# Attention phase: bias bands built from an overlapping profile read plus a reversing matmul, q/k split storage and score matmuls re-laid out, one output-projection tile moved

A Trainium2 kernel in Tile, reviewed for correctness before it was run.

## The reference

~~~python
import math
import jax, jax.numpy as jnp
from jax import lax
import numpy as np
D_MODEL = 1024
BATCH = 1
SEQ = 2048
DEPTH = 1
CHUNK = 64
A_LEFT_CHUNKS = 8
A_BAND = (A_LEFT_CHUNKS + 1) * CHUNK
HEAD_DIM = 64
MIX_WIDTH = D_MODEL
A_HEADS = 8
A_WIDTH = A_HEADS * HEAD_DIM
B_HEADS = 4
B_WIDTH = B_HEADS * 2 * HEAD_DIM
A_MAX_REL = 128
A_REL_SIZE = 2 * A_MAX_REL + 1
T5_BUCKETS = 32
T5_MAX_DIST = 128
D_FF = 2816
CONV_WIDTH = 3
Q_BLOCK = 128
RMS_EPS = 1e-6
IN_COLS = 3 * A_WIDTH + 3 * B_WIDTH
kernel_name = "hybrid_chunked_diff_convffn_trunk"
def rmsnorm(x, g):
    xf = x.astype(jnp.float32)
    y = xf * lax.rsqrt(jnp.mean(xf * xf, axis=-1, keepdims=True) + RMS_EPS)
    return (y * g.astype(jnp.float32)).astype(x.dtype)
def t5_bucket(rel):
    nb = T5_BUCKETS // 2
    ret = jnp.where(rel > 0, nb, 0)
    n = jnp.abs(rel)
    max_exact = nb // 2
    is_small = n < max_exact
    nf = jnp.maximum(n, 1).astype(jnp.float32)
    large = max_exact + (jnp.log(nf / max_exact) / math.log(T5_MAX_DIST / max_exact)
                         * (nb - max_exact)).astype(jnp.int32)
    large = jnp.minimum(large, nb - 1)
    return ret + jnp.where(is_small, n, large)
def chunked_band_attention(q, k, v, rel_table):
    b, s, h, dh = q.shape
    nc = s // CHUNK
    qc = q.reshape(b, nc, CHUNK, h, dh)
    pad = ((0, 0), (A_LEFT_CHUNKS * CHUNK, 0), (0, 0), (0, 0))
    kp = jnp.pad(k, pad).reshape(b, nc + A_LEFT_CHUNKS, CHUNK, h, dh)
    vp = jnp.pad(v, pad).reshape(b, nc + A_LEFT_CHUNKS, CHUNK, h, dh)
    kb = jnp.concatenate([kp[:, j:j + nc] for j in range(A_LEFT_CHUNKS + 1)], axis=2)
    vb = jnp.concatenate([vp[:, j:j + nc] for j in range(A_LEFT_CHUNKS + 1)], axis=2)
    scores = jnp.einsum("bcqhd,bckhd->bhcqk", qc, kb).astype(jnp.float32) * (dh ** -0.5)
    qq = jnp.arange(CHUNK)[:, None]
    m = jnp.arange(A_BAND)[None, :]
    dist = A_LEFT_CHUNKS * CHUNK + qq - m
    idx = jnp.clip(dist, -A_MAX_REL, A_MAX_REL) + A_MAX_REL
    bias = rel_table[:, idx].astype(jnp.float32)
    kpos = (jnp.arange(nc)[:, None] - A_LEFT_CHUNKS) * CHUNK + jnp.arange(A_BAND)[None, :]
    valid = (kpos >= 0)[None, None, :, None, :]
    scores = jnp.where(valid, scores + bias[:, None], -jnp.inf)
    p = jax.nn.softmax(scores, axis=-1).astype(v.dtype)
    o = jnp.einsum("bhcqk,bckhd->bcqhd", p, vb)
    return o.reshape(b, s, h * dh)
def diff_attention(q, k, v, t5_table, lam, subln_g, lam_init):
    b, s = q.shape[0], q.shape[1]
    nblk = s // Q_BLOCK
    qblocks = q.reshape(b, nblk, Q_BLOCK, 2 * B_HEADS, HEAD_DIM).transpose(1, 0, 2, 3, 4)
    kpos = jnp.arange(s)
    kchunk = kpos // CHUNK
    def block(args):
        qblk, i = args
        qpos = i * Q_BLOCK + jnp.arange(Q_BLOCK)
        sc = jnp.einsum("bqhd,bkhd->bhqk", qblk, k).astype(jnp.float32) * (HEAD_DIM ** -0.5)
        bucket = t5_bucket(kpos[None, :] - qpos[:, None])
        bias = jnp.transpose(t5_table[bucket], (2, 0, 1)).astype(jnp.float32)
        allowed = kchunk[None, :] <= (qpos // CHUNK)[:, None]
        sc = jnp.where(allowed, sc + bias, -jnp.inf)
        p = jax.nn.softmax(sc, axis=-1).reshape(b, B_HEADS, 2, Q_BLOCK, s)
        w = p[:, :, 0] - lam * p[:, :, 1]
        return jnp.einsum("bhqk,bkhe->bqhe", w.astype(v.dtype), v)
    o = lax.map(block, (qblocks, jnp.arange(nblk)))
    o = o.transpose(1, 0, 2, 3, 4).reshape(b, s, B_HEADS, 2 * HEAD_DIM)
    o = rmsnorm(o, subln_g) * (1.0 - lam_init)
    return o.reshape(b, s, B_WIDTH)
def causal_dwconv(u, w, bias):
    s = u.shape[1]
    up = jnp.pad(u, ((0, 0), (CONV_WIDTH - 1, 0), (0, 0)))
    out = bias + up[:, 0:s] * w[0]
    for j in range(1, CONV_WIDTH):
        out = out + up[:, j:j + s] * w[j]
    return out
def setup_inputs(seed: int = 0) -> dict:
    key = jax.random.key(seed)
    ks = jax.random.split(key, 20)
    f32 = jnp.float32
    nrm = lambda k, shape, scale: (jax.random.normal(k, shape, f32) * scale)
    return {
        "x": nrm(ks[0], (BATCH, SEQ, D_MODEL), 1.0),
        "attn_norm_g": 1.0 + nrm(ks[1], (DEPTH, D_MODEL), 0.02),
        "w_in": nrm(ks[2], (DEPTH, D_MODEL, IN_COLS), D_MODEL ** -0.5),
        "a_rel_bias": nrm(ks[3], (DEPTH, A_HEADS, A_REL_SIZE), 0.2),
        "t5_bias": nrm(ks[4], (T5_BUCKETS, 2 * B_HEADS), 0.2),
        "lambda_q1": nrm(ks[5], (DEPTH, HEAD_DIM), 0.1),
        "lambda_k1": nrm(ks[6], (DEPTH, HEAD_DIM), 0.1),
        "lambda_q2": nrm(ks[7], (DEPTH, HEAD_DIM), 0.1),
        "lambda_k2": nrm(ks[8], (DEPTH, HEAD_DIM), 0.1),
        "subln_g": 1.0 + nrm(ks[9], (DEPTH, 2 * HEAD_DIM), 0.02),
        "w_out": nrm(ks[10], (DEPTH, MIX_WIDTH, D_MODEL), MIX_WIDTH ** -0.5),
        "ffn_norm_g": 1.0 + nrm(ks[11], (DEPTH, D_MODEL), 0.02),
        "w_up": nrm(ks[12], (DEPTH, D_MODEL, 2 * D_FF), D_MODEL ** -0.5),
        "conv_w": nrm(ks[13], (DEPTH, CONV_WIDTH, 2 * D_FF), CONV_WIDTH ** -0.5),
        "conv_b": nrm(ks[14], (DEPTH, 2 * D_FF), 0.02),
        "w_down": nrm(ks[15], (DEPTH, D_FF, D_MODEL), D_FF ** -0.5),
        "final_norm_g": 1.0 + nrm(ks[16], (D_MODEL,), 0.02),
    }
def reference(x, attn_norm_g, w_in, a_rel_bias, t5_bias, lambda_q1, lambda_k1, lambda_q2,
              lambda_k2, subln_g, w_out, ffn_norm_g, w_up, conv_w, conv_b, w_down, final_norm_g):
    b, s, _ = x.shape
    for l in range(DEPTH):
        h = rmsnorm(x, attn_norm_g[l])
        proj = h @ w_in[l]
        qa, ka, va, qb, kb, vb = jnp.split(proj, 6, axis=-1)
        oa = chunked_band_attention(qa.reshape(b, s, A_HEADS, HEAD_DIM),
                                    ka.reshape(b, s, A_HEADS, HEAD_DIM),
                                    va.reshape(b, s, A_HEADS, HEAD_DIM),
                                    a_rel_bias[l])
        lam_init = 0.8 - 0.6 * math.exp(-0.3 * l)
        lam = (jnp.exp(jnp.sum(lambda_q1[l].astype(jnp.float32) * lambda_k1[l].astype(jnp.float32)))
               - jnp.exp(jnp.sum(lambda_q2[l].astype(jnp.float32) * lambda_k2[l].astype(jnp.float32)))
               + lam_init)
        ob = diff_attention(qb.reshape(b, s, 2 * B_HEADS, HEAD_DIM),
                            kb.reshape(b, s, 2 * B_HEADS, HEAD_DIM),
                            vb.reshape(b, s, B_HEADS, 2 * HEAD_DIM),
                            t5_bias, lam, subln_g[l], lam_init)
        x = x + jnp.concatenate([oa, ob], axis=-1) @ w_out[l]
        h = rmsnorm(x, ffn_norm_g[l])
        u = causal_dwconv(h @ w_up[l], conv_w[l], conv_b[l])
        gate, val = jnp.split(u, 2, axis=-1)
        x = x + (jax.nn.silu(gate) * val) @ w_down[l]
    return rmsnorm(x, final_norm_g)
_drawn_inputs = setup_inputs
def setup_inputs(seed=0):
    import zlib
    import numpy as np
    out = dict(_drawn_inputs(seed))
    spreads = {}
    factors = {'a_rel_bias': 6.279,
     'lambda_q1': 8.0,
     'lambda_k2': 2.745,
     'subln_g': 4.618,
     'ffn_norm_g': 4.076,
     'conv_b': 4.297,
     'final_norm_g': 2.86}
    for name, (base, spread) in spreads.items():
        noise = np.random.default_rng([zlib.crc32(name.encode()), seed]).standard_normal(out[name].shape)
        drawn = base * np.exp(spread * noise) if base else spread * noise
        out[name] = __import__('jax').numpy.asarray(drawn.astype(out[name].dtype))
    for name, factor in factors.items():
        out[name] = (out[name] * factor).astype(out[name].dtype)
    return out
~~~

## The kernel before

This version passed the check below.

Parts that the change does not touch are left out, as marked.

~~~python
from contextlib import ExitStack
import concourse.bass as bass
import concourse.tile as tile
from concourse import bass_isa, mybir
from concourse.masks import make_identity
from concourse._compat import with_exitstack
F16 = mybir.dt.float16
F32 = mybir.dt.float32
I32 = mybir.dt.int32
BF16 = mybir.dt.bfloat16
AF = mybir.ActivationFunctionType
ALU = mybir.AluOpType
AX = mybir.AxisListType
PSUM = bass.MemoryType.PSUM
DRAM = bass.MemoryType.DRAM
P = 128
S = 2048
D = 1024
NC = D // P
NT = S // P
TG = 512
NG = S // TG
DFF = 2816
NB = DFF // P
EPS = 1e-6
NEG = -1.0e38
BIG = -3.0e38
PROF = 383
HP = 1000
HA = 1000
NH2 = 8
LAG = 2
KF = True
Q1 = True
FIRST = "xwxxxw"
WF = False
PT = lambda tg, t: tg < 4
YB = 3
WQ = (2,)
LASTK = 3
MB = 3
T0 = 5
T1 = 10
AT = 0
XP = lambda tg, t: tg > 0
QS = 2.0 ** -19
LN14 = 9.704060527839234
AP = (0,)
BP = lambda i, g: g == 1 and i % 2 == 1
# ... lines 50 to 57 left out
NK = NB // 2
K1S = 9
TERMS = ((0, 0), (0, 1), (1, 0))
@with_exitstack
def kernel_body(
    ctx: ExitStack,
    tc: tile.TileContext,
    x: bass.AP,
    g_attn: bass.AP,
    w_in: bass.AP,
    rel_rev: bass.AP,
    t5_t: bass.AP,
    lams: bass.AP,
    subln: bass.AP,
    w_out: bass.AP,
    g_ffn: bass.AP,
    w_up: bass.AP,
    conv_w: bass.AP,
    conv_b: bass.AP,
    w_down: bass.AP,
    g_fin: bass.AP,
    out: bass.AP,
):
    nc = tc.nc
    V, A = nc.vector, nc.scalar
    const = ctx.enter_context(tc.tile_pool(name="const", bufs=1))
    tiny = ctx.enter_context(tc.tile_pool(name="tiny", bufs=3))
    dram = ctx.enter_context(tc.tile_pool(name="dram", bufs=1, space=DRAM))
    hpool = ctx.enter_context(tc.tile_pool(name="hpool", bufs=4))
    fac = const.tile([P, NC], F32, name="fac")
    nc.gpsimd.memset(fac, 0.0)
    A.activation(fac, fac, AF.Square)
    ident = const.tile([P, P], F32, name="ident")
    make_identity(nc, ident)
    ones = const.tile([P, P], F32, name="ones")
    V.memset(ones, 1.0)
    def pow2_floor(dst, src, least):
        V.tensor_scalar(dst, src, least, None, ALU.max)
        V.tensor_scalar(dst.bitcast(I32), dst.bitcast(I32), 0x7F800000, None, ALU.bitwise_and)
    def rsqrt(dst, ss, n, scale, eps, mul):
        w = tiny.tile([P, 4], F32, name="rs_v", bufs=4)[:, :n]
        y = tiny.tile([P, 4], F32, name="rs_y", bufs=4)[:, :n]
        a = tiny.tile([P, 4], F32, name="rs_a", bufs=4)[:, :n]
        k = 0.5 / (mul * mul)
        V.tensor_scalar(w, ss, scale * k, eps * k, ALU.mult, ALU.add)
        V.tensor_scalar(y.bitcast(I32), w.bitcast(I32), 1, None, ALU.logical_shift_right)
        V.tensor_scalar(y.bitcast(I32), y.bitcast(I32), -1.0, float(0x5F3759DF - 2 ** 22 - 2 ** 31), ALU.mult, ALU.add)
        for it in range(3):
# ... lines 106 to 110 left out
            V.scalar_tensor_tensor(dst if it == 2 else y, a, 1.5, y, ALU.subtract, ALU.mult)
    def split(hi, lo, src, scale):
        A.activation(hi, src, AF.Copy, scale=scale)
        V.scalar_tensor_tensor(lo, src, scale, hi, ALU.mult, ALU.subtract)
    def root_floor(dst, ss, least):
        V.tensor_scalar(dst, ss, least, None, ALU.max)
# ... lines 117 to 119 left out
    def row_squares(raw, gmax, junk):
        ss = tiny.tile([P, 1], F32, name="ws_ss")
        A.activation(junk, raw, AF.Square, scale=gmax, accum_out=ss)
        return ss
    def all_rows(ss, bank):
        m = bank()
        nc.tensor.matmul(m[:, :1], lhsT=ones, rhs=ss, start=True, stop=True)
        return m[:, :1]
    def scale_of(total, f, top, least):
        E = tiny.tile([P, 1], F32, name="ws_E", bufs=8)
        root_floor(E, total, least)
        RE = tiny.tile([P, 1], F32, name="ws_RE", bufs=8)
        V.reciprocal(RE, E)
        gs = tiny.tile([P, 8], F32, name="ws_gs")[:, :f.shape[1]]
        V.tensor_scalar(gs, f, RE, top, ALU.mult, ALU.mult)
        return E, RE, gs
    def norm_scale(r, src, junk):
        ss = tiny.tile([P, 1], F32, name="ss")
        A.activation(junk, src, AF.Square, accum_out=ss)
        rsqrt(r, ss, 1, 1.0 / D, EPS, 1024.0)
    ga = const.tile([P, NC], F32, name="ga")
    nc.sync.dma_start(ga, g_attn)
    gam = const.tile([P, 1], F32, name="gam")
    V.tensor_reduce(gam, ga, AX.X, ALU.max, apply_absolute_value=True)
    gfm = const.tile([P, 1], F32, name="gfm")
    gf = const.tile([P, NC], F32, name="gf")
    sub = const.tile([P, 1], F32, name="sub")
    cw = const.tile([P, 2 * NB, 3], F32, name="cw")
    cb = const.tile([P, 2 * NB], F32, name="cb")
    x1d = dram.tile([NT, P, D], F32, name="x1d")
    oTd = dram.tile([NG, P, 2, NC - 1, 4, P], F16, name="oTd")
    rep = dram.tile([16, P, PROF], F32, name="rep")
    prof = dram.tile([16, PROF], F32, name="prof")
    td = dram.tile([2, 7, TG, 2, TG], F16, name="td")
    wdd = dram.tile([NK, P, 4, 2, 7, P], F16, name="wdd")
    gd = dram.tile([NB, P, S], F32, name="gd")
    nlam = const.tile([P, 1], F32, name="nlam")
    lnk = const.tile([P, 1], F32, name="lnk")
    ea = const.tile([P, NB], F32, name="ea")
    pw = const.tile([P, NK], F32, name="pw")
    wds = {}
    def wd_factor(kb, m):
        V.tensor_reduce(m[:, 0:1], m, AX.X, ALU.max)
        pow2_floor(pw[:, kb:kb + 1], m[:, 0:1], 2.0 ** -60)
        wds[kb] = tiny.tile([P, 1], F32, name="wd_sc", bufs=2)
        V.reciprocal(wds[kb], pw[:, kb:kb + 1])
        V.tensor_scalar(wds[kb], wds[kb], 2.0 ** 12, None, ALU.mult)
    hT = []
    repf = rep.rearrange("h a b -> h (a b)")
    with ExitStack() as at:
        kv = at.enter_context(tc.tile_pool(name="kv", bufs=8))
        sb = at.enter_context(tc.tile_pool(name="sb", bufs=2))
        wpool = at.enter_context(tc.tile_pool(name="wpool", bufs=1))
        gran = at.enter_context(tc.tile_pool(name="gran", bufs=8))
        ps_mm = at.enter_context(tc.tile_pool(name="ps_mm", bufs=MB, space=PSUM))
        ps_s = at.enter_context(tc.tile_pool(name="ps_s", bufs=7 - MB, space=PSUM))
        ps_o = at.enter_context(tc.tile_pool(name="ps_o", bufs=1, space=PSUM))
        o_bank, o_n = ps_o.tile([P, 4, P], F32, name="o"), [0]
        def bank_a():
            return ps_mm.tile([P, P], F32, name="am", tag="mm")
# ... lines 180 to 182 left out
        def granule(name, n=1024, dt=F32):
            shape = [P, n] if dt == F32 else [P, 2, n]
            return gran.tile(shape, dt, name=name, tag="S", bufs=8)
        def to_h(xt, h, t):
            r = tiny.tile([P, 1], F32, name="tn_r")
            hl = granule("hl", D, F16)
            norm_scale(r, xt, hl.bitcast(F32).rearrange("p a b -> p (a b)"))
            split(hl[:, 0], hl[:, 1], xt, r)
            nc.sync.dma_start_transpose(
                h.rearrange("p a c t -> p (a c) t")[:, :, t * P:(t + 1) * P],
                hl.rearrange("p a b -> p (a b)"))
        def fetch_x(i):
            xt = granule("xt")
            nc.sync.dma_start(xt, x[i * P:(i + 1) * P, :])
            return xt
        def make_h(tg, xts=None):
            h = hpool.tile([P, 2, NC, TG], F16, name="h")
            hT.append(h)
            for t in range(4):
                xt = xts[t] if xts else fetch_x(tg * 4 + t)
                if not PT(tg, t):
                    to_h(xt, h, t)
                    continue
                r = tiny.tile([P, 1], F32, name="tn_r")
                xs = granule("xs")
                norm_scale(r, xt, xs)
                if XP(tg, t):
                    nc.gpsimd.tensor_tensor(xs, xt, r.to_broadcast([P, D]), ALU.mult)
                else:
                    A.activation(xs, xt, AF.Copy, scale=r)
                for half in range(2):
                    T = ps_s.tile([P, 4, P], F32, name="T", tag="s")
                    for j in range(4):
                        c = half * 4 + j
                        nc.tensor.transpose(T[:, j], xs[:, c * P:(c + 1) * P], ident)
                    cs = slice(half * 4, half * 4 + 4)
                    split(h[:, 0, cs, t * P:(t + 1) * P], h[:, 1, cs, t * P:(t + 1) * P], T, 1.0)
        def make_lambda():
            nc.scalar.dma_start(gf, g_ffn)
            V.tensor_reduce(gfm, gf, AX.X, ALU.max, apply_absolute_value=True)
            nc.scalar.dma_start(sub, subln)
            V.tensor_scalar(sub, sub, 0.8 * 2.0 ** -11, None, ALU.mult)
# ... lines 225 to 228 left out
            lv = sb.tile([P, 4, 64], F32, name="lv", tag="osb", bufs=2)
            nc.scalar.dma_start(lv, lams.rearrange("o (a b) -> o a b", a=4).to_broadcast([P, 4, 64]))
            lj = sb.tile([P, 64], F32, name="lj", tag="osb", bufs=2)
            e = tiny.tile([P, 2], F32, name="e", tag="nb")
# ... lines 233 to 236 left out
            lam = tiny.tile([P, 1], F32, name="lam", tag="sc", bufs=3)
# ... lines 238 to 240 left out
            E = tiny.tile([P, 1], F32, name="lamE", tag="nsc", bufs=3)
            V.tensor_tensor(E, nlam, lam, ALU.max)
            V.tensor_scalar(E, E, float(S), 1.0, ALU.mult, ALU.add)
            V.tensor_scalar(E.bitcast(I32), E.bitcast(I32), 23, None, ALU.logical_shift_right)
            V.tensor_scalar(lnk, E.bitcast(I32), -127.0 - 14.0, -LN14 / 14.0, ALU.add, ALU.mult)
        def replicate(h0, rows):
            nc.gpsimd.dma_start(prof[h0:h0 + 8], rows)
            nc.gpsimd.dma_start(rep[h0:h0 + 8].rearrange("h p j -> p h j"),
                                prof[h0:h0 + 8].unsqueeze(0).to_broadcast([P, 8, PROF]))
        def make_profiles():
            rr = sb.tile([8, 257], F32, name="rr", tag="PT", bufs=3)
            nc.gpsimd.dma_start(rr, rel_rev)
            pa = sb.tile([8, PROF], F32, name="pa", tag="HL", bufs=2)
            V.tensor_copy(pa[:, 0:127], rr[:, 0:1].to_broadcast([8, 127]))
            V.tensor_copy(pa[:, 127:PROF], rr[:, 0:256])
            replicate(0, pa)
        def make_profiles_b():
            t5 = sb.tile([8, 32], F32, name="t5", tag="PT", bufs=3)
            nc.gpsimd.dma_start(t5, t5_t)
            pb = sb.tile([8, PROF], F32, name="pb", tag="HL", bufs=2)
            for j0, j1, k in T5_RUNS:
                V.tensor_copy(pb[:, j0:j1], t5[:, k:k + 1].to_broadcast([8, j1 - j0]))
            replicate(8, pb)
        def fetch_w(p, j):
            base = p * P if p < 4 else 1536 + (p - 4) * P
            raw = wpool.tile([P, NC, P], F32, name="wraw", bufs=2)
            nc.sync.dma_start(raw, w_in[:, base + 512 * j: base + 512 * j + P].rearrange("(c p) n -> p c n", p=P))
            return raw
        def scan_w(w, p, j, raw=None):
            raw = raw or fetch_w(p, j)
            hl = wpool.tile([P, 2, NC, P], F16, name="whl", bufs=4)
            ss = row_squares(raw, gam, hl.rearrange("p a c n -> p (a c n)").bitcast(F32)
                             .rearrange("p (c n) -> p c n", c=NC))
            w["raw"][j] = raw, hl, ss
        def load_w(w, j, first=False):
            raw, hl, ss = w["raw"].pop(j)
            E, RE, gs = scale_of(all_rows(ss, bank_a), ga, 2.0 ** 13, 2.0 ** -80)
            if first:
                for c in range(NC):
                    V.tensor_scalar(raw[:, c], raw[:, c], gs[:, c:c + 1], None, ALU.mult)
                A.activation(hl[:, 0], raw, AF.Copy)
                V.tensor_tensor(hl[:, 1], raw, hl[:, 0], ALU.subtract)
            else:
                nc.gpsimd.tensor_tensor(raw, raw, gs.unsqueeze(2).to_broadcast([P, NC, P]), ALU.mult)
                A.activation(hl[:, 0], raw, AF.Copy)
                nc.gpsimd.tensor_tensor(hl[:, 1], raw, hl[:, 0], ALU.subtract)
            w["hl"][j], w["E"][j] = hl, (E, RE)
        def load_bias(w, p):
            (Eq, REq), (Ek, REk), (Ev, _) = (w["E"][j] for j in range(3))
            sc = tiny.tile([P, 1], F32, name="sc", bufs=3)
            V.tensor_scalar(sc, Eq, Ek, 2.0 ** -11, ALU.mult, ALU.mult)
            nsc = tiny.tile([P, 1], F32, name="nsc", bufs=3)
            V.tensor_scalar(nsc, sc, -1.0, None, ALU.mult)
            isc = tiny.tile([P, 1], F32, name="isc", bufs=3)
            V.tensor_scalar(isc, REq, REk, 2.0 ** 11, ALU.mult, ALU.mult)
            w["sc"], w["nsc"] = sc, nsc
            near = kv.tile([P, 2, 256], F32, name="near", bufs=2)
            h0 = 2 * p
            nc.sync.dma_start(
                near, repf[h0:h0 + 2, 127:127 + P * (PROF - 1)]
                .rearrange("h (p m) -> p h m", m=PROF - 1)[:, :, 0:256])
            A.activation(near, near, AF.Copy, scale=isc)
            if p < 4:
                V.tensor_scalar(fac[:, p:p + 1], Ev, 2.0 ** -4, None, ALU.mult)
                far = kv.tile([P, 2, 384], F32, name="far", bufs=1)
                V.tensor_copy(far, near[:, :, 0:1].to_broadcast([P, 2, 384]))
                V.memset(far[64:128, :, 0:64], NEG)
                w["far"] = far
            else:
                u = tiny.tile([P, 1], F32, name="u", bufs=3)
                V.tensor_scalar(u, Ev, 2.0 ** -4, None, ALU.mult)
                w["u"] = u
            V.memset(near[0:64, :, 192:256], NEG)
            w["near"] = near
        def project(ps, hl, h, t0, t1, step):
            n = 0
            for c in range(NC):
                for a, b in TERMS:
                    nc.tensor.matmul(ps, lhsT=hl[:, a, c, :], rhs=h[:, b, c, t0:t1], start=n == 0, stop=n == 3 * NC - 1)
                    n += 1
                    if n % step == 0 and n < 3 * NC:
                        yield
        def proj_k(w, tg):
            ps = ps_mm.tile([P, TG], F32, name="mm")
            yield from project(ps, w["hl"][1], hT[tg], 0, TG, 6)
            ks = w["k"][tg] = kv.tile([P, 2, TG], F16, name="ks")
            with tc.high_priority(offset=HP):
                split(ks[0:64, 0], ks[64:128, 0], ps[0:64], QS)
                split(ks[64:128, 1], ks[0:64, 1], ps[64:128], QS)
            yield
        def proj_v(w, tg):
            ps = ps_mm.tile([P, TG], F32, name="mm")
            yield from project(ps, w["hl"][2], hT[tg], 0, TG, 6)
            vs = w["v"][tg] = kv.tile([P, 2, 4, P], F16, name="vs")
            vt = granule("vt", TG, F16)
            with tc.high_priority(offset=HP):
                split(vt[:, 0], vt[:, 1], ps, QS)
            nc.sync.dma_start_transpose(vs.rearrange("p a t q -> p (a t) q"), vt.rearrange("p a b -> p (a b)"))
            yield
        def proj_v_first(w, tg):
            vs = w["v"][tg] = kv.tile([P, 2, 4, P], F16, name="vs")
            hl, h = w["hl"][2], hT[tg]
            ps = ps_mm.tile([P, 4, P], F32, name="mm")
            for t in range(4):
                n = 0
                for c in range(NC):
                    for a, b in TERMS:
                        nc.tensor.matmul(ps[:, t], lhsT=h[:, a, c, t * P:(t + 1) * P], rhs=hl[:, b, c, :],
                                         start=n == 0, stop=n == 3 * NC - 1)
                        n += 1
            with tc.high_priority(offset=HP):
                split(vs[:, 0], vs[:, 1], ps, QS)
        def proj_q(w, k):
            i0 = w["halves"][k] * 2
            ps = ps_mm.tile([P, 2 * P], F32, name="mq", tag="mm")
            yield from project(ps, w["hl"][0], hT[i0 // 4], i0 % 4 * P, (i0 % 4 + 2) * P, 12)
            qs = w["q"][w["halves"][k]] = kv.tile([P, 2, 2, 2 * P], F16, name="qs", bufs=4)
            with tc.high_priority(offset=HP):
                for hd, (a, b) in enumerate(((0, 64), (64, 128))):
                    split(qs[a:b, hd, 0], qs[a:b, hd, 1], ps[a:b], QS)
            nc.scalar.dma_start(qs[64:128, 0, 0], qs[0:64, 0, 0])
            nc.scalar.dma_start(qs[0:64, 1, 0], qs[64:128, 1, 0])
            yield
        def scores(ps, w, i, k0, k1):
            g = k0 // TG
            ks, kc, qc = w["k"][g], slice(k0 - g * TG, k1 - g * TG), slice(i % 2 * P, (i % 2 + 1) * P)
            qs = w["q"][i // 2]
            for hd in range(2):
                nc.tensor.matmul(ps[hd], lhsT=qs[:, hd, 0, qc], rhs=ks[:, hd, kc], start=True, stop=False)
            for hd, (a, b) in enumerate(((0, 64), (64, 128))):
                nc.tensor.matmul(ps[hd], lhsT=qs[a:b, hd, 1, qc], rhs=ks[a:b, hd, kc], start=False, stop=True)
        ORDER = [4, 5, 0, 6, 1, 7, 2, 3]
        oTl = {}
        def store_oT(c, tg, osb):
            hl = sb.tile([P, 2, TG], F16, name="ohl", bufs=1)
            src = osb.rearrange("p a b -> p (a b)")
            A.activation(hl[:, 0], src, AF.Copy)
            V.tensor_tensor(hl[:, 1], src, hl[:, 0], ALU.subtract)
            last = c == ORDER[-1]
            st = kv.tile([P, 2, 4, P], F16, name="ost_l", tag="vs") if last else \
                sb.tile([P, 2, 4, P], F16, name="ost", bufs=1)
            nc.sync.dma_start_transpose(st.rearrange("p a t q -> p (a t) q"), hl.rearrange("p a b -> p (a b)"))
            if last:
                oTl[tg] = st
                return
            nc.sync.dma_start(oTd[tg, :, :, ORDER.index(c)], st)
        def pieces(k0, k1, cuts):
            at_ = sorted({k0, k1} | {c for c in cuts if k0 < c < k1} | set(range(-(-k0 // TG) * TG, k1, TG)))
            return [(a, b) for a, b in zip(at_[:-1], at_[1:]) if b > a]
        def front_a(w, i):
            W = min(i * P, 512) + P
            k0 = (i + 1) * P - W
            N = min(W, 256)
            F = W - N
            mx = tiny.tile([P, 2, 2], F32, name="mx")
            l = tiny.tile([P, 2], F32, name="l")
            nb = tiny.tile([P, 2], F32, name="nb")
            hl = sb.tile([P, 2, 2, W], F16, name="phl", tag="HL", bufs=2)
            pt = sb.tile([P, 2, 2, W // P, P], F16, name="pt", tag="PT", bufs=3)
            Sm, m = [granule("St", W) for hd in range(2)], [BIG, BIG]
            for part, (a, b) in enumerate(((F, W), (0, F))):
                if a == b:
                    continue
                ps = [ps_s.tile([P, 512], F32, name="s") for hd in range(2)]
                for ka, kb in pieces(k0 + a, k0 + b, ()):
                    scores([p_[:, ka - k0 - a:kb - k0 - a] for p_ in ps], w, i, ka, kb)
                for hd in range(2):
                    bias = w["far"][:, hd, 384 - F:] if part else w["near"][:, hd, 256 - N:]
                    V.tensor_tensor_reduce(Sm[hd][:, a:b], ps[hd][:, :b - a], bias, 1.0, m[hd],
                                           ALU.add, ALU.max, mx[:, hd, part:part + 1])
# ... lines 411 to 413 left out
            for hd in range(2):
                St = Sm[hd]
                A.activation(St, St, AF.Exp, bias=nb[:, hd:hd + 1], scale=w["sc"], accum_out=l[:, hd:hd + 1])
                A.activation(hl[:, 0, hd], St, AF.Copy)
                (nc.gpsimd if hd in AP else V).tensor_tensor(hl[:, 1, hd], St, hl[:, 0, hd], ALU.subtract)
            nc.sync.dma_start_transpose(pt.rearrange("p a h b q -> p (a h b) q"),
                                        hl.rearrange("p a h w -> p (a h w)"))
            rl = tiny.tile([P, 2], F32, name="rl", bufs=6)
            V.reciprocal(rl, l)
            w["P"][i] = pt, rl, k0
        def back_a(w, i):
            pt, rl, k0 = w["P"].pop(i)
            tg, t = i // 4, i % 4
            if tg not in w["o"]:
                w["o"][tg] = sb.tile([P, 4, P], F32, name="osb", bufs=2), 0
# ... lines 429 to 431 left out
            for hd in range(2):
                for b in range(nb_):
                    kt = k0 // P + b
                    vs = w["v"][kt // 4]
                    for k_, (a, c_) in enumerate(TERMS):
                        nc.tensor.matmul(o[:, hd], lhsT=pt[:, a, hd, b], rhs=vs[:, c_, kt % 4, hd * 64:hd * 64 + 64],
                                         start=b == 0 and k_ == 0, stop=b == nb_ - 1 and k_ == 2)
# ... lines 439 to 446 left out
        def front_b(w, i):
            W = (i + 1) * P
            F = W - min(W, 256)
            l = tiny.tile([P, 2, 2], F32, name="lb")
            nb = tiny.tile([P, 2], F32, name="nb")
            gr = [(g0, min(W, g0 + 1024)) for g0 in range(0, W, 1024)]
            Sm = [[granule("St", b - a) for a, b in gr] for hd in range(2)]
            mx, m = tiny.tile([P, 2, 8], F32, name="mxb"), [BIG, BIG]
            for f, (a, b) in enumerate(reversed(pieces(0, W, (F,)))):
                ps = [ps_s.tile([P, 512], F32, name="s") for hd in range(2)]
# ... lines 457 to 474 left out
            rl = tiny.tile([P, 2], F32, name="rl", bufs=6)
            V.reciprocal(rl, l[:, :, 0])
            ratio = tiny.tile([P, 1], F32, name="ratio")
            V.tensor_scalar(ratio, rl[:, 1:2], l[:, 0, 0:1], nlam, ALU.mult, ALU.mult)
            pts = []
            for g, (a, b) in enumerate(gr):
# ... lines 481 to 486 left out
                hl = sb.tile([P, 2, n], F16, name="phl", tag="HL", bufs=2)
                A.activation(hl[:, 0], Sm[0][g], AF.Copy)
                nc.gpsimd.tensor_tensor(hl[:, 1], Sm[0][g], hl[:, 0], ALU.subtract)
                pt = sb.tile([P, 2, n // P, P], F16, name="pt", tag="PT", bufs=3)
# ... lines 491 to 494 left out
        def back_b(w, i):
            pts, rl = w["P"].pop(i)
            tg, t = i // 4, i % 4
            if tg not in w["o"]:
                w["o"][tg] = sb.tile([P, 4, P], F32, name="osb", bufs=2), 0
                w["ssq"][tg] = tiny.tile([P, 4], F32, name="ssq")
            (osb, done), ssq = w["o"][tg], w["ssq"][tg]
            o = o_tile()
            for pt, kt0, n in pts:
                for j in range(n):
                    kt = kt0 + j
                    vs = w["v"][kt // 4]
                    for k_, (a_, c_) in enumerate(TERMS):
                        nc.tensor.matmul(o, lhsT=pt[:, a_, j], rhs=vs[:, c_, kt % 4, :],
                                         start=kt == 0 and k_ == 0, stop=kt == i and k_ == 2)
                    if j % 4 == 3 and kt < i:
                        yield
            V.tensor_scalar(osb[:, t], o, rl[:, 0:1], w["u"], ALU.mult, ALU.mult)
            A.activation(o, osb[:, t], AF.Square, accum_out=ssq[:, t:t + 1])
            w["o"][tg] = osb, done + 1
            if done == 3:
                r = tiny.tile([P, 4], F32, name="rb")
                rsqrt(r, ssq, 4, 1.0 / P, EPS, 2.0 ** 11)
                V.tensor_tensor(osb, osb, r.unsqueeze(2).to_broadcast([P, 4, P]), ALU.mult)
                store_oT(w["p"], tg, osb)
            yield
        wam = const.tile([P, NC], F32, name="wam")
        wo, oinv = [], []
        def scan_wo():
            for c in range(NC):
                raw = wpool.tile([P, D], F32, name="woraw", tag="wraw", bufs=2)
                nc.sync.dma_start(raw, w_out[c * P:(c + 1) * P, :])
                A.activation(raw, raw, AF.Square, accum_out=wam[:, c:c + 1])
        def scan_wd():
            m = tiny.tile([P, 4], F32, name="wd_m", bufs=2)[:, :2]
            for b in range(2):
                raw = wpool.tile([P, D], F32, name="wdfirst", tag="wraw", bufs=2)
                nc.sync.dma_start(raw, w_down[b * P:(b + 1) * P, :])
                V.tensor_reduce(m[:, b:b + 1], raw, AX.X, ALU.max, apply_absolute_value=True)
            wd_factor(0, m)
        def load_wo():
            ss = tiny.tile([P, 1], F32, name="ws_ss")
# ... lines 537 to 540 left out
            iv = const.tile([P, 1], F32, name="oinv")
            V.tensor_scalar(iv, E, 2.0 ** -13, None, ALU.mult)
            oinv.append(iv)
            for c in range(NC):
                if c % 4 == 0:
                    hl = hpool.tile([P, 2, 4, D], F16, name="wohl", tag="h")
                raw = wpool.tile([P, D], F32, name="woraw", tag="wraw", bufs=2)
                nc.sync.dma_start(raw, w_out[c * P:(c + 1) * P, :])
                split(hl[:, 0, c % 4], hl[:, 1, c % 4], raw, gs[:, c:c + 1])
                wo.append(hl[:, :, c % 4])
        def out_proj(pc):
            for t in range(4):
                ss = tiny.tile([P, 2], F32, name="ss2")
                xs = []
                for sd in range(2):
                    i = (2 * pc + sd) * 4 + t
                    oT = wpool.tile([P, 2, NC - 1, P], F16, name="oT", tag="whl", bufs=4)
                    nc.sync.dma_start(oT.rearrange("p a c q -> p (a c) q"),
                                      oTd[2 * pc + sd, :, :, :, t].rearrange("p a c q -> p (a c) q"))
                    lhs = [oT[:, :, c] for c in range(NC - 1)] + [oTl[2 * pc + sd][:, :, t]]
                    xt = sb.tile([P, D], F32, name="x1k", tag="HL", bufs=2) if pc and sd else \
                        wpool.tile([P, D], F32, name="x1", tag="wraw", bufs=2)
                    nc.sync.dma_start(xt, x[i * P:(i + 1) * P, :])
                    ps = [ps_mm.tile([P, TG], F32, name="omm", tag="mm") for n in range(2)]
                    for n in range(2):
                        k = 0
                        for c, oc in enumerate(lhs):
                            for a, b in TERMS:
                                nc.tensor.matmul(ps[n], lhsT=oc[:, a], rhs=wo[ORDER[c]][:, b, n * TG:(n + 1) * TG],
                                                 start=k == 0, stop=k == 3 * NC - 1)
                                k += 1
                                if k % 6 == 0 and k < 3 * NC:
                                    yield
                        xn = xt[:, n * TG:(n + 1) * TG]
                        V.scalar_tensor_tensor(xn, ps[n], oinv[0], xn, ALU.mult, ALU.add)
                        yield
                    nc.gpsimd.dma_start(x1d[i], xt)
                    xn = granule("xn")
                    A.activation(xn, xt, AF.Square, accum_out=ss[:, sd:sd + 1])
                    xs.append((xt, xn))
                r = tiny.tile([P, 2], F32, name="r2")
                rsqrt(r, ss, 2, 1.0 / D, EPS, 256.0)
                for sd, (xt, xn) in enumerate(xs):
                    A.activation(xn, xt, AF.Copy, scale=r[:, sd:sd + 1])
                H = slice(0, TG), slice(TG, D)
                L, R = (xn for _, xn in xs)
                T12, T34 = granule("T12"), granule("T34")
                V.tensor_tensor(T12[:, H[0]], R[:, H[0]], L[:, H[0]], ALU.subtract)
                V.tensor_tensor(T12[:, H[1]], R[:, H[1]], T12[:, H[0]], ALU.subtract)
                nc.gpsimd.tensor_tensor(T34[:, H[0]], R[:, H[1]], R[:, H[0]], ALU.subtract)
                V.tensor_tensor(T34[:, H[1]], L[:, H[1]], T12[:, H[1]], ALU.subtract)
                for op, n, src, eng in ((0, 2, L, nc.gpsimd), (2, 1, R[:, H[1]], V), (3, 2, T12, V), (5, 2, T34, V)):
                    hl = gran.tile([P, n, 2, TG], F16, name="hl", tag="S", bufs=8)
                    s3 = src.rearrange("p (n d) -> p n d", n=n)
                    A.activation(hl[:, :, 0], s3, AF.Copy)
                    eng.tensor_tensor(hl[:, :, 1], s3, hl[:, :, 0], ALU.subtract)
                    nc.sync.dma_start(
                        td[pc, op:op + n, t * P:(t + 1) * P].rearrange("n t a d -> t n (a d)"),
                        hl.rearrange("p n a d -> p n (a d)"))
        def weights(n):
            p = ORDER[n]
            order = list(range(NT)) if p < 4 else [i for a in range(NT // 2) for i in (a, NT - 1 - a)]
            halves = []
            for i in order:
                if i // 2 not in halves:
                    halves.append(i // 2)
            return dict(p=p, order=order, halves=halves, hl={}, E={}, raw={}, k={}, v={}, q={}, P={}, o={}, ssq={})
        def run(unit):
            for _ in unit:
# ... lines 610 to 617 left out
        for tg in range(NG):
            make_h(tg, xts if tg == 0 else None)
            if tg == 0:
                for k, j in enumerate((2, 1, 0)):
                    scan_w(w, ORDER[0], j, raws[k] if k < len(raws) else None)
                    load_w(w, j, (True, KF, Q1)[k])
            proj_v_first(w, tg)
            run(proj_k(w, tg))
# ... lines 626 to 666 left out
        CHUNKS = {NH2 - 2: 32, NH2 - 1: 28}
        UNTIL = {NH2 - 1: 11}
# ... lines 669 to 720 left out
    def down_scale(k1):
        t = tiny.tile([P, NK], F32, name="ds_t", bufs=1)[:, :k1]
        a1 = tiny.tile([P, 1], F32, name="ds_a1", bufs=1)
        a2 = tiny.tile([P, 1], F32, name="ds_a2", bufs=1)
# ... lines 725 to 730 left out
        iv = const.tile([P, 1], F32, name=f"dinv{k1}")
        V.tensor_scalar(iv, a2, 2.0 ** -23, None, ALU.mult)
        V.reciprocal(a1, a2)
        sc = const.tile([P, k1], F32, name=f"gsc{k1}")
        V.tensor_scalar(sc, pw[:, :k1], a1, 2.0 ** 11, ALU.mult, ALU.mult)
        return sc, iv
    tpool = [ctx.enter_context(tc.tile_pool(name=f"tpool{i}", bufs=1, reuse_waits="tile")) for i in range(3)]
    ps_f = ctx.enter_context(tc.tile_pool(name="ps_f", bufs=8, space=PSUM, reuse_waits="tile"))
    def bank_f():
        return ps_f.tile([P, TG], F32, name="am", tag="mm")
    with ExitStack() as fx:
        wr_ = fx.enter_context(tc.tile_pool(name="wr", bufs=1, reuse_waits="tile"))
        wu = [fx.enter_context(tc.tile_pool(name=f"wu{i}", bufs=1, reuse_waits="tile")) for i in range(2)]
        uy = fx.enter_context(tc.tile_pool(name="uy", bufs=1, reuse_waits="tile"))
        def product(ps, hl, pc, wop, top, start=True):
            Tt = T[pc * 7 + top]
            k = 0
# ... lines 748 to 752 left out
        def tmp():
            return uy.tile([P, TG], F32, name="tmp", bufs=4)
        side = [nc.scalar]
        def wd_fetch(kb, c):
            src = w_down[2 * kb * P:2 * (kb + 1) * P, :].rearrange("(b p) (h c n) -> c p b h n", p=P, h=2, n=P)
            raw = uy.tile([P, 2, 2, P], F32, name="wdraw", bufs=2)
# ... lines 759 to 762 left out
        def wd_scan(kb, c, raw):
            if c == 0:
                wdm[kb] = tiny.tile([P, 4], F32, name="wd_m", bufs=2)
            V.tensor_reduce(wdm[kb][:, c:c + 1], raw, AX.XYZ, ALU.max, apply_absolute_value=True)
            if c == 3:
                wd_factor(kb, wdm[kb])
        def hi(dst, src, scale):
            A.activation(dst, src, AF.Copy, scale=scale)
        def lo(dst, src, scale, h):
            V.scalar_tensor_tensor(dst, src, scale, h, ALU.mult, ALU.subtract)
        class Quarter:
            def __init__(self, kb, c):
                self.kb, self.c, self.raw = kb, c, wd_fetch(kb, c)
            def hi1(self):
                self.hl = uy.tile([P, 2, 7, P], F16, name="wdhl", bufs=1)
# ... lines 778 to 794 left out
        class Weights:
            def __init__(self, b):
                self.b = b
                self.gm = tiny.tile([P, 2], F32, name="gm", bufs=4)
                self.edge = [tiny.tile([P, 2], F32, name="edge", bufs=6) for j in range(2)]
            def fetch(self):
                b = self.b
                self.raw = wr_.tile([P, 2, NC, P], F32, name="wuraw", bufs=1)
# ... lines 803 to 806 left out
            def scan(self):
                self.Sx = wr_.tile([P, 4, TG], F32, name="Sx", bufs=1)
# ... lines 809 to 812 left out
            def factors(self):
                E, RE, self.gs = scale_of(self.ss, gf, 2.0 ** 12, 2.0 ** -80)
                inv = tiny.tile([P, 1], F32, name="uinv")
                V.tensor_scalar(inv, E, 2.0 ** -20, None, ALU.mult)
                self.taps = []
                for j in range(2):
                    tp = tiny.tile([P, 3], F32, name="taps", bufs=6)
# ... lines 820 to 833 left out
            def part(self, k, low):
                o0, n, src = self.parts[k]
                if k == 0 and not low:
                    self.hl = wu[self.b % 2].tile([P, 2, 7, TG], F16, name="wuhl")
# ... lines 838 to 842 left out
            def first(self):
                self.fetch()
                self.scan()
                ss = tiny.tile([P, 1], F32, name="ws_a2")
# ... lines 847 to 856 left out
        class Piece:
            def __init__(self, b, pc):
                self.b, self.pc, self.u = b, pc, ups[b]
            def halo(self):
                self.U = [uy.tile([P, D + 2], F32, name="U", bufs=4) for j in range(2)]
# ... lines 862 to 870 left out
            def product(self, s):
                hl, pc = self.u.hl, self.pc
                if s in (0, 1, 2, 3, 5):
                    ps = ps_f.tile([P, TG], F32, name="mm")
# ... lines 875 to 897 left out
            def conv(self, j, tap):
                if tap == 2:
                    Y = uy.tile([P, D], F32, name="Y", bufs=YB)
# ... lines 901 to 907 left out
                else:
                    Y = self.val if j else self.G
# ... lines 910 to 920 left out
            def bounds(self):
# ... lines 922 to 924 left out
                gx = tiny.tile([P, 1], F32, name="gx")
# ... lines 926 to 933 left out
        T = {}
        for k, op in enumerate((0, 4, 5, 3, 1, 6, 2, 7, 11, 12, 10, 8, 13, 9)):
            if k % 2 == 0:
                pool, tag = {2: (tpool[1], "t"), 3: (tpool[2], "t"), 4: (tpool[0], "t")}.get(k // 2, (hpool, "h"))
                slot = pool.tile([P, 2, 2, 4, TG], F16, name="T", tag=tag)
# ... lines 939 to 943 left out
        ET = mybir.EngineType
# ... lines 945 to 1040 left out
    with ExitStack() as dx:
        pools = [dx.enter_context(tc.tile_pool(name=n, bufs=1, reuse_waits="tile"))
# ... lines 1043 to 1049 left out
        for kb in range(NK):
            if kb < 7:
                pool, tag = (hpool, "h") if kb in (0, 1, 5, 6) else (tpool[{2: 0, 3: 2, 4: 1}[kb]], "t")
                slot = pool.tile([P, 8192], F16, name="wd", tag=tag)
                tails.append(slot[:, 7168:].bitcast(F32))
            else:
                slot = wl[kb - 7].tile([P, 7168], F16, name="wd", tag="w")
# ... lines 1057 to 1059 left out
        def load_g(q, kb, scale):
# ... lines 1061 to 1063 left out
            S = tail().rearrange("p (a n) -> p a n", a=4)
# ... lines 1065 to 1068 left out
            g = gops.tile([P, 2, 7, P], F16, name="ghl", bufs=5)
# ... lines 1070 to 1072 left out
        def down(q, k0, k1, scale):
            ps = [ps_f.tile([P, TG], F32, name="mm") for _ in range(7)]
# ... lines 1075 to 1087 left out
            return ps
        def add(xt, ps, iv):
            m1, m6, m7, m5, m4, m2, m3 = ps
            x11, x12, x21, x22 = xt[:, 1, :TG], xt[:, 1, TG:], xt[:, 0, :TG], xt[:, 0, TG:]
# ... lines 1092 to 1105 left out
        for q in range(NT // 2):
# ... lines 1107 to 1111 left out
            xt = xs_.tile([P, 2, D], F32, name="xt", tag="x")
# ... lines 1113 to 1117 left out
            if first:
                fg = jp.tile([P, D], F32, name="fg")
                nc.scalar.dma_start(fg, g_fin.to_broadcast([P, D]))
            H = slice(0, TG), slice(TG, D)
            for sd in (0, 1):
                ss = tiny.tile([P, 2], F32, name="ss")
                for h in range(2):
                    y = jp.tile([P, TG], BF16, name="y", bufs=2)
                    A.activation(y, xt[:, sd, H[h]], AF.Square, accum_out=ss[:, h:h + 1])
                V.tensor_tensor(ss[:, 0:1], ss[:, 0:1], ss[:, 1:2], ALU.add)
                r = tiny.tile([P, 1], F32, name="r_f")
# ... lines 1129 to 1136 left out
def kernel(**inputs):
# ... lines 1138 to 1163 left out
    for name, v in lay.items():
        v = _np.ascontiguousarray(v)
        arrays[f"in_{name}_dram"] = v
        args.append(nc.dram_tensor(f"in_{name}_dram", v.shape, _mybir.dt.from_np(v.dtype), kind="ExternalInput").ap())
    args.append(nc.dram_tensor("out_dram", (S, D), F32, kind="ExternalOutput").ap())
# ... lines 1169 to 1173 left out
~~~

## The change

The change removes the 128-fold DRAM replication of the bias profiles. Each band is now loaded by an overlapping read of `prof`, flipped across partitions by a matmul with the anti-identity `turn`, and scaled on the way out of PSUM. Queries and keys keep hi and lo halves in plain layout for both heads, so two DMA copies per query block and the cross-partition splits disappear, and scores become three 64-row matmuls per head. The space saved in `qs` pays for a dedicated `x1k` tile in the output projection.

~~~diff
--- before.py
+++ after.py
@@ -88,8 +88,12 @@
     nc.gpsimd.memset(fac, 0.0)
     A.activation(fac, fac, AF.Square)
     ident = const.tile([P, P], F32, name="ident")
     make_identity(nc, ident)
+    turn = const.tile([P, P], F32, name="turn")
+    nc.gpsimd.memset(turn, 0.0)
+    nc.gpsimd.affine_select(out=turn, in_=turn, compare_op=ALU.not_equal, fill=1.0, base=1 - P, pattern=[[1, P]],
+                            channel_multiplier=1)
     ones = const.tile([P, P], F32, name="ones")
     V.memset(ones, 1.0)
     def pow2_floor(dst, src, least):
         V.tensor_scalar(dst, src, least, None, ALU.max)
@@ -147,9 +151,8 @@
     cw = const.tile([P, 2 * NB, 3], F32, name="cw")
     cb = const.tile([P, 2 * NB], F32, name="cb")
     x1d = dram.tile([NT, P, D], F32, name="x1d")
     oTd = dram.tile([NG, P, 2, NC - 1, 4, P], F16, name="oTd")
-    rep = dram.tile([16, P, PROF], F32, name="rep")
     prof = dram.tile([16, PROF], F32, name="prof")
     td = dram.tile([2, 7, TG, 2, TG], F16, name="td")
     wdd = dram.tile([NK, P, 4, 2, 7, P], F16, name="wdd")
     gd = dram.tile([NB, P, S], F32, name="gd")
@@ -164,9 +167,8 @@
         wds[kb] = tiny.tile([P, 1], F32, name="wd_sc", bufs=2)
         V.reciprocal(wds[kb], pw[:, kb:kb + 1])
         V.tensor_scalar(wds[kb], wds[kb], 2.0 ** 12, None, ALU.mult)
     hT = []
-    repf = rep.rearrange("h a b -> h (a b)")
     with ExitStack() as at:
         kv = at.enter_context(tc.tile_pool(name="kv", bufs=8))
         sb = at.enter_context(tc.tile_pool(name="sb", bufs=2))
         wpool = at.enter_context(tc.tile_pool(name="wpool", bufs=1))
@@ -242,26 +244,22 @@
             V.tensor_tensor(E, nlam, lam, ALU.max)
             V.tensor_scalar(E, E, float(S), 1.0, ALU.mult, ALU.add)
             V.tensor_scalar(E.bitcast(I32), E.bitcast(I32), 23, None, ALU.logical_shift_right)
             V.tensor_scalar(lnk, E.bitcast(I32), -127.0 - 14.0, -LN14 / 14.0, ALU.add, ALU.mult)
-        def replicate(h0, rows):
-            nc.gpsimd.dma_start(prof[h0:h0 + 8], rows)
-            nc.gpsimd.dma_start(rep[h0:h0 + 8].rearrange("h p j -> p h j"),
-                                prof[h0:h0 + 8].unsqueeze(0).to_broadcast([P, 8, PROF]))
         def make_profiles():
             rr = sb.tile([8, 257], F32, name="rr", tag="PT", bufs=3)
             nc.gpsimd.dma_start(rr, rel_rev)
             pa = sb.tile([8, PROF], F32, name="pa", tag="HL", bufs=2)
             V.tensor_copy(pa[:, 0:127], rr[:, 0:1].to_broadcast([8, 127]))
             V.tensor_copy(pa[:, 127:PROF], rr[:, 0:256])
-            replicate(0, pa)
+            nc.gpsimd.dma_start(prof[0:8], pa)
         def make_profiles_b():
             t5 = sb.tile([8, 32], F32, name="t5", tag="PT", bufs=3)
             nc.gpsimd.dma_start(t5, t5_t)
             pb = sb.tile([8, PROF], F32, name="pb", tag="HL", bufs=2)
             for j0, j1, k in T5_RUNS:
                 V.tensor_copy(pb[:, j0:j1], t5[:, k:k + 1].to_broadcast([8, j1 - j0]))
-            replicate(8, pb)
+            nc.gpsimd.dma_start(prof[8:16], pb)
         def fetch_w(p, j):
             base = p * P if p < 4 else 1536 + (p - 4) * P
             raw = wpool.tile([P, NC, P], F32, name="wraw", bufs=2)
             nc.sync.dma_start(raw, w_in[:, base + 512 * j: base + 512 * j + P].rearrange("(c p) n -> p c n", p=P))
@@ -294,13 +292,15 @@
             isc = tiny.tile([P, 1], F32, name="isc", bufs=3)
             V.tensor_scalar(isc, REq, REk, 2.0 ** 11, ALU.mult, ALU.mult)
             w["sc"], w["nsc"] = sc, nsc
             near = kv.tile([P, 2, 256], F32, name="near", bufs=2)
-            h0 = 2 * p
-            nc.sync.dma_start(
-                near, repf[h0:h0 + 2, 127:127 + P * (PROF - 1)]
-                .rearrange("h (p m) -> p h m", m=PROF - 1)[:, :, 0:256])
-            A.activation(near, near, AF.Copy, scale=isc)
+            rows = granule("rows", 2 * 256)
+            src = prof[2 * p:2 * p + 2, 0:256]
+            nc.sync.dma_start(rows.rearrange("p (h m) -> p h m", h=2),
+                              bass.AP(src.tensor, src.offset, [[1, P], [PROF, 2], [1, 256]]))
+            ps = ps_mm.tile([P, TG], F32, name="turned", tag="mm")
+            nc.tensor.matmul(ps, lhsT=turn, rhs=rows, start=True, stop=True)
+            A.activation(near.rearrange("p h m -> p (h m)"), ps, AF.Copy, scale=isc)
             if p < 4:
                 V.tensor_scalar(fac[:, p:p + 1], Ev, 2.0 ** -4, None, ALU.mult)
                 far = kv.tile([P, 2, 384], F32, name="far", bufs=1)
                 V.tensor_copy(far, near[:, :, 0:1].to_broadcast([P, 2, 384]))
@@ -324,10 +324,9 @@
             ps = ps_mm.tile([P, TG], F32, name="mm")
             yield from project(ps, w["hl"][1], hT[tg], 0, TG, 6)
             ks = w["k"][tg] = kv.tile([P, 2, TG], F16, name="ks")
             with tc.high_priority(offset=HP):
-                split(ks[0:64, 0], ks[64:128, 0], ps[0:64], QS)
-                split(ks[64:128, 1], ks[0:64, 1], ps[64:128], QS)
+                split(ks[:, 0], ks[:, 1], ps, QS)
             yield
         def proj_v(w, tg):
             ps = ps_mm.tile([P, TG], F32, name="mm")
             yield from project(ps, w["hl"][2], hT[tg], 0, TG, 6)
@@ -353,23 +352,19 @@
         def proj_q(w, k):
             i0 = w["halves"][k] * 2
             ps = ps_mm.tile([P, 2 * P], F32, name="mq", tag="mm")
             yield from project(ps, w["hl"][0], hT[i0 // 4], i0 % 4 * P, (i0 % 4 + 2) * P, 12)
-            qs = w["q"][w["halves"][k]] = kv.tile([P, 2, 2, 2 * P], F16, name="qs", bufs=4)
+            qs = w["q"][w["halves"][k]] = kv.tile([P, 2, 2 * P], F16, name="qs", bufs=4)
             with tc.high_priority(offset=HP):
-                for hd, (a, b) in enumerate(((0, 64), (64, 128))):
-                    split(qs[a:b, hd, 0], qs[a:b, hd, 1], ps[a:b], QS)
-            nc.scalar.dma_start(qs[64:128, 0, 0], qs[0:64, 0, 0])
-            nc.scalar.dma_start(qs[0:64, 1, 0], qs[64:128, 1, 0])
+                split(qs[:, 0], qs[:, 1], ps, QS)
             yield
         def scores(ps, w, i, k0, k1):
             g = k0 // TG
             ks, kc, qc = w["k"][g], slice(k0 - g * TG, k1 - g * TG), slice(i % 2 * P, (i % 2 + 1) * P)
             qs = w["q"][i // 2]
-            for hd in range(2):
-                nc.tensor.matmul(ps[hd], lhsT=qs[:, hd, 0, qc], rhs=ks[:, hd, kc], start=True, stop=False)
-            for hd, (a, b) in enumerate(((0, 64), (64, 128))):
-                nc.tensor.matmul(ps[hd], lhsT=qs[a:b, hd, 1, qc], rhs=ks[a:b, hd, kc], start=False, stop=True)
+            for n, (qa, ka) in enumerate(TERMS):
+                for hd, (a, b) in enumerate(((0, 64), (64, 128))):
+                    nc.tensor.matmul(ps[hd], lhsT=qs[a:b, qa, qc], rhs=ks[a:b, ka, kc], start=n == 0, stop=n == 2)
         ORDER = [4, 5, 0, 6, 1, 7, 2, 3]
         oTl = {}
         def store_oT(c, tg, osb):
             hl = sb.tile([P, 2, TG], F16, name="ohl", bufs=1)
@@ -557,9 +552,9 @@
                     oT = wpool.tile([P, 2, NC - 1, P], F16, name="oT", tag="whl", bufs=4)
                     nc.sync.dma_start(oT.rearrange("p a c q -> p (a c) q"),
                                       oTd[2 * pc + sd, :, :, :, t].rearrange("p a c q -> p (a c) q"))
                     lhs = [oT[:, :, c] for c in range(NC - 1)] + [oTl[2 * pc + sd][:, :, t]]
-                    xt = sb.tile([P, D], F32, name="x1k", tag="HL", bufs=2) if pc and sd else \
+                    xt = kv.tile([P, D], F32, name="x1k", bufs=1) if pc and sd else \
                         wpool.tile([P, D], F32, name="x1", tag="wraw", bufs=2)
                     nc.sync.dma_start(xt, x[i * P:(i + 1) * P, :])
                     ps = [ps_mm.tile([P, TG], F32, name="omm", tag="mm") for n in range(2)]
                     for n in range(2):
~~~

## The check

The check is the build for the chip, then a run in the instruction-level simulator with its race detector on. The run must end, and the outputs must be finite and agree with the reference within bounds. The ways it can end:

A. it passes
B. a data race: two accesses to the same memory (SBUF, PSUM or DRAM) that nothing orders, a PSUM bank conflict among them
C. a semaphore race: a wait that different increments can meet, or an increment or clear that is not ordered with a wait and can change what the wait sees
D. deadlock or hang: instructions wait on each other for ever, whether the build finds the cycle, the simulator stops, or the run times out
E. NaN or inf turns up in an output or on the way
F. wrong values: finite, but they differ from the reference by more than the check allows
G. a read of memory that was never written or still holds another tile's data, or an access out of bounds
H. the build refuses the kernel: no space, an operand or instruction that the hardware rules do not allow, or a check of the builder such as low-precision accumulation
I. the chip stops the program with an error

## The review, before the run

**Bias indexing.** The old read took flat element `127 + 382p + m` of a `[P, 383]` replica, which is row p, column `127 - p + m`. The new AP `[[1, P], [PROF, 2], [1, 256]]` gives `rows[p, h, m] = prof[2p'+h, p + m]`, where p' is the head pair. `affine_select` with base -127, pattern step 1 and channel multiplier 1 keeps zero where `p + j - 127 != 0` and fills 1.0 elsewhere, so `turn` is the anti-identity. The matmul yields `rows[127 - j]`, which is `prof[h, 127 - j + m]`: identical to before. The largest index is 14·383 + 127 + 383 + 255 = 6127, the last element of `prof`. All 512 columns of `rows` are written before the matmul reads them, and the profile values are finite, so zero times data is safe.

**Ordering on `prof`.** The writers are the GpSimd DMAs `prof[0:8], pa` and `prof[8:16], pb`; the reader is the sync DMA built from `src.tensor` and `src.offset`. The AP still names the tile's tensor, so access tracking should add the read-after-write wait. This rests on a hand-built, self-overlapping AP being tracked. Repeated source bytes are harmless.

**PSUM for `turned`.** It is 512 fp32, one bank, tag "mm" with three slots. `load_w` already takes a bank from the same tag at similar points. A suspended projection holds one, so `turned` finds a slot. ACT evacuates it into `near` before the `NEG` memset, and Tile orders both. Total banks remain 3 + 4 + 1 = 8.

**`rows` granule.** It uses tag "S" with eight slots of 4 KiB and needs 2 KiB. `front_b` holds at most four score granules, and `rows` dies at its matmul. No cycle over slots is visible.

**Scores.** `ks[:, 0]` and `ks[:, 1]` are now hi and lo, with head 0 on partitions 0–63 and head 1 on 64–127; `qs` matches. `TERMS` gives qh·kh, qh·kl and ql·kh, the same three products as the old K=128 plus K=64 pair. Start is on n=0 and stop on n=2. The two heads interleave, but `ps[0]` and `ps[1]` are separate banks, so neither start clears the other's written bits. Pieces within one bank run one after another under bank-level dependencies. Each `ps` tile is a bank of its own and is written by one row group only, so within it the row-tile collision in the Trainium skill's page "PSUM — Partial Sum Buffer" does not arise. Operands starting at partition 64 were already used by the old low term.

**Splits.** ACT writes hi, then Vector reads one PSUM input plus hi. Partition ranges now agree throughout. Scale `QS` is unchanged.

**`x1k`.** With `bufs=1`, the tile's last use in trip t is the scaled `Copy` into `xn`, traced before trip t+1 allocates it. The store to `x1d` also precedes that. This serialises trips but cannot deadlock.

**SBUF space, the least trusted place.** Bytes per partition in the attention phase:
- `hpool` 65536.
- `kv` 48128: `qs` falls 8192 to 4096 and `x1k` adds 4096, net zero.
- `sb` 33792.
- `wpool` 24576.
- `gran` 32768.

That sums to 204800. With about 2944 for `const` (including 512 for `turn`) and about 4064 for visible `tiny` tags, the total is near 211800. The usable size is about 212992, by the skill's page "SBUF — State Buffer". Roughly 1.1 KiB is left for tiles in the omitted lines. The FFN phase counts to about 211400 from visible tiles, and the down phase also looks tight. The extra 512 bytes of `turn` lives through all three phases, so only a large hidden tile would break the build.

**Numerics.** The fp32 matmul by 0/1 rows only moves values, and the score terms are unchanged.

Chances: A 0.80, B 0.03, C 0.01, D 0.03, E 0.01, F 0.03, G 0.01, H 0.07, I 0.01.

Forecast: A

## The result

The version passed the check. It also gave the right result on a Trainium2 chip.

## Which parts matter

Each of these was run through the same check:

- the change without its part at lines 328 to 362 (from `split(ks[0:64, 0], ks[64:128, 0], ps[0:64], QS)`) of the kernel before: was refused by the build ("IndexError: slice (Some(0), Some(128), None) for dimension 2 is out of range [0, 2] for [128, 2, 2, 256] /   line 719, in kernel_body: attention() /   line 695, in attention: next(fr)")
- the change without its part at lines 368 to 561 (from `for hd in range(2):`) of the kernel before: was refused by the build ("IndexError: too many indices for AP: access pattern is 3-dimensional, but 4 were indexed /   line 716, in kernel_body: attention() /   line 692, in attention: next(fr)")

## Why

The version passed the check and gave the right result on a Trainium2 chip. The reasons below come from the printed code. The two left-out runs decide only one point, the coupling of the `qs` layout to `scores`.

**Layout of q and k.** `split(qs[:, 0], qs[:, 1], ps, QS)` and the matching line for `ks` store hi at index 0 and lo at index 1, with head 0 on partitions 0–63 and head 1 on 64–127. `scores` reads exactly that through `qs[a:b, qa, qc]` and `ks[a:b, ka, kc]`. `TERMS` gives qh·kh, qh·kl and ql·kh, the three products of the old code.

Each half of this re-layout alone is refused. New `scores` on the old four-dimensional `qs` gave "slice (Some(0), Some(128), None) for dimension 2 is out of range [0, 2] for [128, 2, 2, 256]". Old `scores` on the new `qs` gave "access pattern is 3-dimensional, but 4 were indexed". Storing lo at index 0 and hi at index 1 in both tiles would have passed both shape checks and lost the qh·kh term (not run).

**Two open accumulation groups.** The heads alternate inside the loop over `TERMS`, so both groups are open together. They stay apart because `ps` holds two `[P, 512]` fp32 tiles, one bank each. With both heads in one bank, the second `start=n == 0` would clear the first group's bits, and its next matmul would overwrite instead of add (not run).

**Flipped bias.** The load gives `rows[j, h, m] = prof[2p + h, j + m]`. `turn` is 1.0 only where row plus column is 127, from `base=1 - P`. The matmul therefore returns `prof[2p + h, 127 - i + m]` on partition i, the same element the old replica gave. The largest index is 14·383 + 127 + 383 + 255 = 6127, the last of 6128. A wrong `base` would select another row or none, with no shape error (not run).

**Order around `prof`, `turned` and `near`.** The write `nc.gpsimd.dma_start(prof[8:16], pb)` and the hand-built read share one DRAM tile through `src.tensor`. The race detector, which covers DRAM, raised nothing. ACT writes all of `near` from PSUM, and `V.memset(near[0:64, :, 192:256], NEG)` follows it in code. Had the memset come first, the evacuation would have erased the mask (not run).

**Slots and space.** `rows` needs 2048 of a 4096-byte slot in tag "S", and `turned` is one bank of tag "mm". The single `x1k` slot is last used by the `Copy` into `xn`, which stands in code before the next trip's `x1k`. In `kv`, `qs` falls from 8192 to 4096 bytes per partition and `x1k` adds 4096, so the pool does not grow. By the review's count of the visible tiles, `x1k` without the smaller `qs` would exceed the space (not run).

**Not settled.** No run isolates the profile change or the move of `x1k`. The margin in SBUF depends partly on lines left out. That the build accepts it is shown; by how many bytes is not.

## On a chip

Nothing shown here says whether the simulator models matmuls of different row tiles meeting in one PSUM bank, which the Trainium skill's page "PSUM — Partial Sum Buffer" says can raise an error or give silently wrong sums. The code keeps the two heads' row groups in separate banks, and the chip run, which gave the right result, closes the question for the inputs it used.

## The review in hindsight

The forecast was right. The deciding steps were two pieces of arithmetic: the element-by-element match of `prof[h, 127 - j + m]` with the old replica, down to index 6127, and the pairing of `TERMS` with the new hi/lo layout. Each closed a way to finite but wrong values. The left-out runs touch the second in shape alone: new `scores` without new `qs`, and the reverse, were refused by the build; the pairing of terms itself rests on the code and the pass.

Two steps were weaker than they read. "access tracking should add the read-after-write wait" was an expectation about the hand-built AP, not a closed point; the silent race detector supports it only afterwards. The space count for the attention phase ended with "Roughly 1.1 KiB is left for tiles in the omitted lines", which visible code could not close. The review said so and kept 0.07 on H, which was fair.

## What to carry to other kernels

When a load through an overlapping access pattern and a permutation matmul replace a replicated table, write out the element index of both forms, compare them at a general position, and check the largest index against the tensor's end. When a tile's layout changes, re-check every reader: here a mismatch in dimension count was refused at build, but swapped hi and lo indices would keep a legal shape. When accumulation groups that each begin with a starting matmul are interleaved, confirm that each has its own PSUM bank, or its own quadrants of it, since on trn2 a starting matmul clears the written bits of the whole bank on the quadrants it writes.
